# A change to a kernel

A Trainium2 kernel in raw Bass. Each change is traced through the code before it is run; then its result is given, and at the end why.

## The inputs

From the reference program:

~~~python
D_MODEL = 1024
BATCH = 1
SEQ = 1024
DEPTH = 2
DEC_BATCH = 8
DEC_SEQ = 4
PAST_LEN = 2048
PAGE_SIZE = 128
N_EVEN = (DEPTH + 1) // 2
N_ODD = DEPTH // 2
W_CONV = D_MODEL // 2
CONV_WIDTH = 31
N_HEADS = 8
HEAD_DIM = 64
KV_HEADS = 2
GROUP = N_HEADS // KV_HEADS
W_ATTN = N_HEADS * HEAD_DIM
KV_W = 2 * KV_HEADS * HEAD_DIM
CMP_STRIDE = 16
CMP_BLOCK = 2 * CMP_STRIDE
SEL_BLOCK = 64
N_SEL = 16
WINDOW = 512
Q_BLOCK = 128
W_POOL = D_MODEL
POOL_WINDOWS = (2, 4, 8, 16)
N_POOL_GROUPS = 4
POOL_GROUP_W = W_POOL // N_POOL_GROUPS
POOL_MAX = 16
LN_EPS = 1e-5
NEG_INF = -1e30
SEL_FORCE = 1e9
DEEPNORM_ALPHA = (2 * DEPTH) ** 0.25
DEEPNORM_BETA = (8 * DEPTH) ** -0.25
EVEN_SPLITS = (W_CONV, W_CONV, W_CONV, W_ATTN, KV_W, KV_W, KV_W, 3 * N_HEADS, W_ATTN)
E_IN = 3 * W_CONV + 2 * W_ATTN + 3 * KV_W + 3 * N_HEADS
kernel_name = 'hybrid_conv_nsa_pool_decoder_step'
~~~

The reference program's inputs, by name, type and shape:

~~~text
x_prompt: float32 [1, 1024, 1024]
x_sample: float32 [8, 4, 1024]
cache_kv_cmp: float32 [1, 160, 128, 2, 2, 64]
cache_kv_sel: float32 [1, 160, 128, 2, 2, 64]
state_win_kv: float32 [1, 8, 512, 2, 2, 64]
state_conv: float32 [1, 8, 30, 512]
state_pool: float32 [1, 8, 15, 1024]
page_table: int32 [8, 16]
w_in_even: float32 [1, 1024, 3352]
w_cmp: float32 [1, 32, 2, 2, 64]
conv_w: float32 [1, 31, 512]
conv_b: float32 [1, 512]
conv_ln_g: float32 [1, 512]
conv_ln_b: float32 [1, 512]
w_out_even: float32 [1, 1024, 1024]
w_in_odd: float32 [1, 1024, 2048]
w_pool_grp: float32 [1, 4, 256, 256]
pool_scale: float32 [1, 1024]
w_out_odd: float32 [1, 1024, 1024]
ln_g: float32 [2, 1024]
ln_b: float32 [2, 1024]
~~~

## The kernel

This version passes the check below. Parts that the changes do not touch are left out, as marked.

~~~python
from contextlib import ExitStack
import numpy as np
import concourse.bass as bass
from concourse import mybir
F32 = mybir.dt.float32
F32R = mybir.dt.float32r
BF16 = mybir.dt.bfloat16
I32 = mybir.dt.int32
ALU = mybir.AluOpType
ACT = mybir.ActivationFunctionType
AX = mybir.AxisListType.X
P = 128
D = 1024
SEQ = 1024
DB, DS = 8, 4
NSAMP = DB * DS
T = SEQ + NSAMP
CH = T // 3
KT = D // P
NTT = SEQ // P + 1
WC = 512
CW = 31
HD = 64
GROUP = 4
PAST, PAGE = 2048, 128
NPG = PAST // PAGE
CSTR = 16
NCP = SEQ // CSTR - 1
NCS = (PAST + DS) // CSTR - 1
SELB = 64
NBLK = PAST // SELB
NFREE = NBLK - 2
NPICK = 16 - 3
WIN = 512
PMAX = 16
ALPHA = 4.0 ** 0.25
EPS = 1e-5
NEG = -1e30
SCALE = HD ** -0.5
O_VAL, O_GLU, O_AG, O_Q, O_KV, O_G, O_BG = 0, 512, 1024, 1536, 2048, 2816, 2840
E_IN = 3352
UW = CW - 1 + SEQ
US = CW - 1 + DS
VW = PMAX - 1 + SEQ
VS = PMAX - 1 + DS
NM = 26
M_KV, M_Q, M_AG, M_BG = 8, 14, 18, 22
LOW_DVE = (13, 25)
def tok(tt):
    return slice(tt * P, min(tt * P + P, T))
def ntok(tt):
    return min(P, T - tt * P)
def program(nc, x_prompt, x_sample, cache_kv_cmp, cache_kv_sel, state_win_kv, state_conv, state_pool, page_table,
# ... lines 54 to 57 left out
    with ctx:
        ctx.enter_context(nc.allow_non_contiguous_dma("small rows and relayouts"))
        base = (nc.sbuf_base + 31) // 32 * 32
        arena = ctx.enter_context(nc.sbuf_tensor("arena", [P, (206016 + 6368) // 4], F32))
        def at(name, shape, dt, off):
            return nc.alloc_sbuf_tensor_at(name, shape, dt, offset=base + off)
        def sems(*names):
            return [ctx.enter_context(nc.semaphore(n)) for n in names]
        dram = lambda name, shape, dt=F32: nc.dram_tensor(name, shape, dt, kind="Internal").ap()
# ... lines 67 to 69 left out
        PS = ctx.enter_context(nc.psum_tensor("PS", [P, 8, 512], F32))
        XH = at("XH", [P, KT, T], F32R, 0)
        XL = at("XL", [P, KT, T], F32R, 33792)
        XHf, XLf = XH[:].bitcast(F32), XL[:].bitcast(F32)
        Q = at("Q", [P, 4, T], F32, 67584)
        BG = at("BG", [P, 4, T], F32, 84480)
        KV = at("KV", [P, 6, T], F32, 101376)
        U = at("U", [P, 4, UW + DB * US], F32, 126720)
        AG = [at(f"AG{i}", [P, T], F32, o) for i, o in enumerate((126720, 132032, 193632, 197856))]
        Y = at("Y", [P, 4, T], F32, 147936)
        WRAW = at("WRAW", [P, 2, KT, P], F32, 164832)
        WH = at("WH", [P, 2, KT, P], F32R, 173024)
        WL = at("WL", [P, 2, KT, P], F32R, 181216)
        SIG = at("SIG", [P, T], F32, 189408)
        CTMP = at("CTMP", [P, 8, 256], F32, 193632)
        AB = at("AB", [P, 2, 2, 256], F32, 201824)
        WB = at("WB", [P, 32, 256], F32, 67584)
        XC = at("XC", [P, 2, 2048], F32, 147936)
        XIN = at("XIN", [P, 3, D], F32, 101376)
        ROWS = at("ROWS", [34, 512], F32, 101376 + 12288)
        WCR = at("WCR", [32, 256], F32, 101376 + 14336)
        PSR = at("PSR", [8, P], F32, 101376 + 15360)
        STC = at("STC", [120, 2, 512], F32, 101376 + 15872)
        cur = [206528]
        def const(name, shape, dt=F32):
            n = int(np.prod(shape[1:])) * (2 if dt == BF16 else 4)
            t = at(name, shape, dt, cur[0])
            cur[0] += (n + 31) // 32 * 32
            return t
        ident = const("ident", [P, P])
        mask_cmp = const("mask_cmp", [P, 120], BF16)
        meanm = const("meanm", [P, P])
        SM = const("SM", [P, 208])
        ULAST_AT = cur[0]
        ULAST = const("ULAST", [P, 4, 62])
        idxf = const("idxf", [P, 40])
        idx = const("idx", [P, 32], I32)
        GTOK_AT = cur[0]
        GTOK = const("GTOK", [P, NTT, 24])
        KCT = const("KCT", [P, 2, 64])
        STAT = const("STAT", [P, 48])
        EPSC = const("EPSC", [P, 1])
        assert cur[0] <= 206016 + 6368, cur[0]
        VC = at("VC", [64, P], F32, ULAST_AT)
        CWT = SM[:, 0:136].rearrange("p (i k) -> p i k", i=4)
        WCT = SM[:, 136:200].rearrange("p (x j) -> p x j", x=2)
        PSC = SM[:, 200:208]
# ... lines 117 to 135 left out
        UROW = at("UROW", [32, 2, 512], F32, 189408)
        G = at("G", [24, T], F32, 202304)
        SMP = at("SMP", [P, 2, DS, DB], F32, GTOK_AT)
        NSQ = 7
        SQ = at("SQ", [P, NSQ, CH], F32, 136256)
        RSTD = at("RSTD", [P, CH], F32, 136256 + NSQ * CH * 4)
        LN_BANK = ((6, 7, 6), (7, 6, 7))
        TM = at("TM", [P, NTT, 768], F32, 164832)
        def x_rows(tt):
            return xp_rows[tok(tt), :] if tt < NTT - 1 else xs_rows
# ... lines 146 to 165 left out
        def flat(banks):
            return banks.rearrange("p a c -> p (a c)")
        def samples(tile_cols):
            return tile_cols.rearrange("p (b t) -> p b t", b=DB)
# ... lines 170 to 221 left out
        def load_w(sp, m):
            at_col = 0
            for c, n in mm_cols(m):
                sp.dma_start(WRAW[:, m % 2, :, at_col:at_col + n], w_in[:, :, c:c + n]).then_inc(s_raw[m % 2], 16)
                at_col += n
        def low(eng, m):
            n = 24 if m == NM else P
            eng.wait_ge(s_wh, m + 1)
            eng.tensor_tensor(WL[:, m % 2, :, 0:n], WRAW[:, m % 2, :, 0:n], WH[:, m % 2, :, 0:n].bitcast(F32),
                              ALU.subtract).then_inc(s_wl, 1)
        def pool_program(po):
            k = [0]
            def link(ins):
                k[0] += 1
                ins.then_inc(s_pool, 1)
                po.wait_ge(s_pool, k[0])
# ... lines 238 to 247 left out
            def gather(n):
                b, hf = n // 2, n % 2
                if n >= 2:
                    po.wait_ge(s_xcfree, n - 1)
                o = 8 + 8 * hf + b
                po.indirect_dma_start(out=XC[:, n % 2, :], out_offset=None, in_=cmp_halves,
                                      in_offset=bass.IndirectOffsetOnAxis(ap=idx[:, o:o + 1], axis=0))\
                    .then_inc(s_xc[n % 2], 16)
# ... lines 256 to 281 left out
            def high(m):
                act.wait_ge(s_raw[m % 2], raw_need[m])
                if m >= 2:
                    act.wait_ge(s_mm, m - 1)
                n = 24 if m == NM else P
                act.activation(WH[:, m % 2, :, 0:n], WRAW[:, m % 2, :, 0:n], ACT.Copy).then_inc(s_wh, 1)
# ... lines 288 to 324 left out
            def square(n):
                c, i = n // 4, n % 4
                act.wait_ge(s_yc, c + 1)
                if n >= NSQ:
                    act.wait_ge(s_sqr, n - NSQ + 1)
                act.activation(SQ[:, n % NSQ, :], Y[:, i, c * CH:c * CH + CH], ACT.Square).then_inc(s_sq, 1)
            def deviation(c):
                act.wait_ge(s_sqr, 4 * c + 4)
                if c:
                    act.wait_ge(s_yn, 4 * c)
                act.activation(RSTD[:, :], PS[:, LN_BANK[1][c], 0:CH], ACT.Sqrt, bias=EPSC[:, :]).then_inc(s_stdc, 1)
# ... lines 336 to 365 left out
        def dve_program(v):
            k = [0]
            def link(ins):
                k[0] += 1
                ins.then_inc(s_dve, 1)
                v.wait_ge(s_dve, k[0])
# ... lines 372 to 398 left out
            def glu(i):
                v.wait_ge(s_ev, 2 + 2 * i + 2)
                v.tensor_tensor(U[:, i, CW - 1:UW], U[:, i, CW - 1:UW], SIG[:, 0:SEQ], ALU.mult)
                us = samples(U[:, i, UW:])[:, :, CW - 1:US]
                link(v.tensor_tensor(us, us, SIG[:, SEQ:T].rearrange("p (b t) -> p b t", b=DB), ALU.mult))
                v.tensor_copy(ULAST[:, i, 0:CW - 1], U[:, i, SEQ:UW])
                v.tensor_copy(ULAST[:, i, CW - 1:].rearrange("p (b t) -> p b t", b=DB), us).then_inc(s_u, 1)
# ... lines 406 to 490 left out
            for c in range(3):
# ... lines 492 to 494 left out
                for i in range(4):
                    v.tensor_tensor(Y[:, i, cols], Y[:, i, cols], RSTD[:, :], ALU.mult).then_inc(s_yn, 1)
            v.wait_ge(s_gt, 1)
            v.tensor_copy(GTOK[:, 0:8, :], PS[:, 5, 0:192].rearrange("p (t g) -> p t g", g=24))
# ... lines 499 to 503 left out
        def pe_program(pe):
# ... lines 505 to 508 left out
            for x in range(2):
                pe.transpose(PS[:, 7, 136 + 32 * x:168 + 32 * x], WCR[:, x * P:x * P + P], ident[0:32, 0:32])
            pe.transpose(PS[:, 7, 200:208], PSR[:, :], ident[0:8, 0:8]).then_inc(s_small, 1)
            pe.wait_ge(s_stc, 16)
            for a in range(2):
# ... lines 514 to 528 left out
            def product(slot, mcols):
                b0 = 3 * slot
                for kk in range(KT):
                    for n, (w, x) in enumerate(((WH, XH), (WH, XL), (WL, XH))):
                        for c in range(3):
                            ins = pe.matmul(PS[0:mcols, b0 + c, 0:CH], w[:, slot, kk, 0:mcols], x[:, kk, c * CH:(c + 1) * CH],
                                            start=(kk == 0 and n == 0), stop=(kk == KT - 1 and n == 2))
                return ins
            def mean(c):
                if c == 2:
                    pe.wait_ge(s_yc, 1)
                for i in range(4):
                    ins = pe.matmul(PS[:, LN_BANK[0][c], 0:CH], meanm[:, :], Y[:, i, c * CH:(c + 1) * CH], start=(i == 0),
                                    stop=(i == 3))
                ins.then_inc(s_mean, 1)
            def variance(c):
                if c == 0:
                    pe.wait_ge(s_yc, 2)
                elif c == 1:
                    pe.wait_ge(s_yc, 3)
                else:
                    pe.wait_ge(s_stdc, 1)
                for i in range(4):
                    pe.wait_ge(s_sq, 4 * c + i + 1)
                    pe.matmul(PS[:, LN_BANK[1][c], 0:CH], meanm[:, :], SQ[:, (4 * c + i) % NSQ, :], start=(i == 0),
                              stop=(i == 3)).then_inc(s_sqr, 1)
            def one(m):
                pe.wait_ge(s_wl, m + 1)
                pe.wait_ge(s_ev, m + 1)
                product(m % 2, 24 if m == NM else P).then_inc(s_mm, 1)
# ... lines 559 to 571 left out
            pe.wait_ge(s_kct, 2)
            pe.transpose(PS[0:NCP, 6, 0:P], KCT[:, 1, 0:NCP], ident[:, :]).then_inc(s_vct, 1)
            one(24)
            pe.wait_ge(s_vc, 1)
# ... lines 576 to 597 left out
        (s_sc, s_nm, s_exp, s_rc, s_scl, s_tpt, s_pted, s_ptea, s_pv, s_om, s_oh, s_ol) = sems(
            "s_sc", "s_nm", "s_exp", "s_rc", "s_scl", "s_tpt", "s_pted", "s_ptea", "s_pv", "s_om", "s_oh", "s_ol")
        PRS = at("PRS", [P, GROUP, SEQ], F32, 16896)
        PRW = at("PRW", [P, GROUP, WIN + P], F32, 50688)
        PRC = at("PRC", [P, GROUP, 64], F32, 60928)
        PT = at("PT", [P, 2, 512], F32, 61952)
        MASKC = at("MASKC", [P, SEQ], BF16, 200800)
        MASKW = at("MASKW", [P, WIN + P], BF16, 202848)
        NMX, DEN, RCP = (STAT[:, 12 * i:12 * i + 12] for i in range(3))
        CMPB, SELBR, WINB = 0, 1, 2
        UNITS = [(qt, gp, br) for qt in range(SEQ // P) for gp in range(2) for br in (SELBR, WINB, CMPB)]
        NP = 2 * len(UNITS)
        NO = 2 * (SEQ // P)
        QBD = at("QBD", [P, DB, 32], F32, 122496)
        SE = at("SE", [P, 64], F32, 124320)
        GR = SE[:, 0:6].rearrange("p (a c) -> p a c", a=2)
        TCOL = SE[:, 6:7]
# ... lines 615 to 617 left out
        EMX, ENM, EDN, ERC = (SE[:, 27 + 4 * i:31 + 4 * i] for i in range(4))
        TI = at("TI", [P, 8], I32, 124320 + 256)
        NEWM = at("NEWM", [P, 2, NSAMP], F32, 124608)
        PTN = at("PTN", [NSAMP, 2, 64], F32, 124864)
        LOW = at("LOW", [P, 8], F32, 125376)
        GSM = at("GSM", [P, P], F32, 125408)
        KCA = at("KCA", [P, DB, 256], F32, 101376)
        KCB = [at("KCB0", [P, 4, 256], F32, 192480), at("KCB1", [P, 4, 256], F32, 196576)]
        KCTS = at("KCTS", [P, 4, 2, P], F32, 159488)
        LT = at("LT", [P, NFREE, NFREE], F32, 114048)
        RG = at("RG", [P, NFREE, NFREE], F32, 192480)
        RE = at("RE", [P, NFREE, NFREE], F32, 196096)
        RING = at("RING", [P, 2, 4096], F32, 126720)
        KTS = at("KTS", [P, 2, 512], F32, 114048)
        SS = at("SS", [P, PAST + NSAMP], F32, 192480)
        SW = at("SW", [P, WIN + NSAMP], F32, 204128)
        PTS = at("PTS", [P, 16, 64], F32, 159488)
        PTW = at("PTW", [P, 4, 64], F32, 163584)
        M128, PC, PTC, OS = (TM[:, 2 * i:2 * i + 2, 512:640] for i in range(4))
        M32, CNT, SCR = (TM[:, 2 * i:2 * i + 2, 256:288] for i in range(3))
        def window(b):
            return TM[:, 4 * (b % 2):4 * (b % 2) + 4, 0:256]
# ... lines 640 to 645 left out
        def key_tiles(u):
            qt, _, br = UNITS[u]
            return {SELBR: list(range(qt + 1)), WINB: list(range(max(0, qt - 4), qt + 1)), CMPB: [0]}[br]
        def nkeys(u):
            return NCP if UNITS[u][2] == CMPB else P * len(key_tiles(u))
        def banks_each(u):
            return -(-nkeys(u) // 512)
        def probs(u, x, k0, n):
            return {SELBR: PRS, WINB: PRW, CMPB: PRC}[UNITS[u][2]][:, x, k0:k0 + n]
        def mask_of(u):
            qt, _, br = UNITS[u]
            n = nkeys(u)
            if br == CMPB:
                return mask_cmp[:, 56 - 8 * qt:56 - 8 * qt + NCP]
            if br == WINB and qt >= 4:
                return MASKW[:, :]
            return MASKC[:, SEQ - n:SEQ]
        PV_PARTS = 4
        SAMPLE = [(("kca",), 12000, 0)]
        for a in range(2):
            SAMPLE += [(("kct", a), 2500, 600), (("take", ("kct", a)), 700, 0)]
        SAMPLE += [(("csc",), 1300, 1600), (("cmax",), 900, 0), (("cexp",), 1200, 0), (("cnorm",), 1200, 0),
                   (("gs",), 1300, 600), (("take", ("gs",)), 700, 0),
                   (("pct",), 1500, 300), (("take", ("pct",)), 500, 0)]
        SAMPLE += [(("rank", a, n), 2500, 0) for a in range(2) for n in range(3)]
        for gi in range(4):
            for i in range(5):
                for b in (2 * gi, 2 * gi + 1):
                    first = i == 0 and b == 2 * gi
                    SAMPLE += [(("kt", b, i), (24000 if gi else 2500) if first else 1300, 600), (("take", ("kt", b, i)), 700, 0)]
                SAMPLE += [(("sc", gi, i), 1300, 700), (("take", ("sc", gi, i)), 700, 0)]
            SAMPLE += [(("new", gi), 1300, 500), (("take", ("new", gi)), 500, 0),
                       (("low", gi), 900, 0), (("sexp", gi), 800, 0), (("srec", gi), 3000, 0), (("sscale", gi), 400, 0)]
            for i in range(3):
                SAMPLE += [(("pt", gi, i), 1300 if i else 4000, 700), (("take", ("pt", gi, i)), 700, 0)]
            SAMPLE += [(("pv", gi, k), 0 if k else 1300, 1600) for k in range(PV_PARTS)]
            if gi < 3:
                SAMPLE.append((("gather", gi + 1), 0, 0))
            SAMPLE.append((("take", ("pv", gi, PV_PARTS - 1)), 700, 0))
            if gi % 2:
                SAMPLE += [(("ot", gi // 2), 1300, 300), (("take", ("ot", gi // 2)), 500, 0)]
        BANK7 = [x[1] for x, _, _ in SAMPLE if x[0] == "take"]
        BANK7.insert(2, ("csc",))
        filled = {x: n + 1 for n, x in enumerate(BANK7)}
        def emptied(x):
            if x == ("csc",):
                return s_cex, 2
            return s_xe, filled[x] - (filled[x] > filled[("csc",)])
        ORDER = []
        turn_unit, unit_last_turn, scores_end = [], {}, {}
        todo = [(u, i) for u in range(len(UNITS)) for i in range(len(key_tiles(u)))]
        at_ns, pair, since, later, to_exp, to_rcp, scaled = 0, 0, 0, [], [], [], -1
        nxt_sample, sample_at = 0, SAMPLE[0][1]
        LAG = 5000
        while pair < NP or todo or nxt_sample < len(SAMPLE):
            if pair == NP and not todo:
                at_ns = max(at_ns, sample_at)
            while nxt_sample < len(SAMPLE) and sample_at <= at_ns:
                x, _, cost = SAMPLE[nxt_sample]
                ORDER.append(x)
                at_ns += cost
                nxt_sample += 1
# ... lines 708 to 725 left out
            else:
                ORDER.append(("S", pair))
                at_ns += nkeys(pair // 2) * 2 + 150
                if pair % 2:
# ... lines 730 to 733 left out
                turned_branch = False
            ORDER += [("E", p) for p in exp_now] + [("C", p) for p in rcp_now]
            scaled = max([scaled] + rcp_now)
            if pair == NP and to_exp:
                ORDER += [("C", p) for p in to_rcp] + [("E", NP - 1), ("C", NP - 1)]
                scaled, to_exp, to_rcp = NP - 1, [], []
            ORDER += later
            later = [("O", u // 3)] if turned_branch else []
            if pair == NP and not todo:
                ORDER.append(("F",))
        NB = 4
        row_bank, row_waits, holder, nxt = [], [], {}, 0
        for j in range(2 * NP):
            n = banks_each(j // 4)
            nxt = (nxt + n - 1) // n * n % NB
            row_waits.append(max(holder.get(nxt + i, -1) for i in range(n)))
            row_bank.append(nxt)
            for i in range(n):
                holder[nxt + i] = j
            nxt = (nxt + n) % NB
        def scores_of(p, h):
            u, b0 = p // 2, row_bank[2 * p + h]
            return flat(PS[:, b0:b0 + banks_each(u), :])[:, 0:nkeys(u)]
        def stat(p, h):
            return 2 * (p % 6) + h
        def evac_count(t):
            return (s_pted, t // 2 + 1) if t % 2 == 0 else (s_ptea, t // 2 + 1)
        def rows_of(b):
            return slice(32 * (b % 4), 32 * (b % 4) + 32)
        def grp_rows(gi):
            return slice(64 * (gi % 2), 64 * (gi % 2) + 64)
        def pe_attention(pe):
            pending = [None]
            def values(t, u, i):
                qt, gp, br = UNITS[u]
                pe.wait_ge(*evac_count(t))
                first = br == SELBR and i == 0
                n = 2 * qt + gp
                if first and n:
                    pe.wait_ge(s_om, n)
                kt = key_tiles(u)[i]
                for h in range(2):
                    hb = HD * h
                    v, rows = {SELBR: (TM[:, kt, 384 + hb:384 + hb + HD], P), WINB: (TM[:, kt, 640 + hb:640 + hb + HD], P),
                               CMPB: (VC[0:NCP, hb:hb + HD], NCP)}[br]
                    ins = pe.matmul(PS[hb:hb + HD, 6, 256 * gp:256 * gp + 256], v, PT[0:rows, t % 2, 256 * h:256 * h + 256],
                                    start=first, stop=(br == CMPB))
                ins.then_inc(s_pv, 1)
            def flush():
                if pending[0]:
                    values(*pending[0])
                pending[0] = None
            def bank7_free(x):
                if filled[x] > 1:
                    pe.wait_ge(*emptied(BANK7[filled[x] - 2]))
            def sample(x):
                if x[0] == "kct":
                    bank7_free(x)
                    pe.wait_ge(s_kc, x[1] + 1)
                    for j in range(4):
                        ins = pe.transpose(PS[:, 7, j * P:j * P + NCS], KCA[0:NCS, 4 * x[1] + j, 0:P], ident[0:NCS, 0:NCS])
                    ins.then_inc(s_xf, 1)
                elif x[0] == "csc":
                    bank7_free(x)
                    pe.wait_ge(s_qbd, 1)
                    for b in range(DB):
                        ins = pe.matmul(PS[rows_of(b), 7, b // 4 * P:b // 4 * P + NCS], QBD[:, b, :], KCTS[:, b % 4, b // 4, 0:NCS],
                                        start=True, stop=True)
                    ins.then_inc(s_xf, 1)
# ... lines 803 to 873 left out
                elif x[0] == "ot":
                    bank7_free(x)
                    pe.transpose(PS[:, 7, 0:P], OS[:, x[1], :], ident[:, :]).then_inc(s_xf, 1)
            pe.wait_ge(s_stdc, 3)
            pe.wait_ge(s_gtok, 1)
            pe.wait_ge(s_tm, NTT)
            for ev in ORDER:
                if ev[0] == "S":
                    p = ev[1]
                    u = p // 2
                    qt, gp, br = UNITS[u]
                    g = 2 * gp + p % 2
                    k0, nk = P * key_tiles(u)[0], nkeys(u)
                    for b in range(0, nk, 512):
                        w = min(512, nk - b)
                        for h in range(2):
                            hb, j = HD * h, 2 * p + h
                            if b == 0 and row_waits[j] >= 0:
                                pe.wait_ge(s_exp, row_waits[j] + 1)
                            keys = {SELBR: KV[hb:hb + HD, 2, :], WINB: KV[hb:hb + HD, 4, :], CMPB: KCT[hb:hb + HD, 0, :]}[br]
                            ins = pe.matmul(PS[:, row_bank[j] + b // 512, 0:w], Q[hb:hb + HD, g, tok(qt)],
                                            keys[:, k0 + b:k0 + b + w], start=True, stop=True)
                            if b + w == nk:
                                ins.then_inc(s_sc, 1)
                    flush()
                elif ev[0] == "T":
                    _, t, u, i = ev
                    pe.wait_ge(s_scl, 4 * u + 4)
                    cols = NCP if UNITS[u][2] == CMPB else P
                    if t >= 2:
                        pe.wait_ge(*evac_count(t - 2))
                    for h in range(2):
                        for gl in range(2):
                            c = 256 * h + P * gl
                            ins = pe.transpose(PS[0:cols, 4 + t % 2, c:c + P], probs(u, 2 * gl + h, i * P, cols), ident[:, :])
                    ins.then_inc(s_tpt, 1)
                    flush()
                    pending[0] = (t, u, i)
                elif ev[0] == "F":
                    flush()
                else:
                    sample(ev)
        def evacuate_turn(eng, copy, t, u, sem):
            eng.wait_ge(s_tpt, t + 1)
            if t >= 2:
                eng.wait_ge(s_pv, t - 1)
            rows = NCP if UNITS[u][2] == CMPB else P
            copy(PT[0:rows, t % 2, :], PS[0:rows, 4 + t % 2, :]).then_inc(sem, 1)
        def act_attention(act):
            copy = lambda o, i: act.activation(o, i, ACT.Copy)
            act.wait_ge(s_al, 4)
            def exponential(p):
                u = p // 2
                if u >= 3:
                    act.wait_ge(s_tpt, unit_last_turn[u - 3] + 1)
                for h in range(2):
                    c = stat(p, h)
                    act.wait_ge(s_nm, 2 * p + h + 1)
                    act.activation(probs(u, 2 * (p % 2) + h, 0, nkeys(u)), scores_of(p, h), ACT.Exp, bias=NMX[:, c:c + 1],
                                   scale=-1.0, accum_out=DEN[:, c:c + 1]).then_inc(s_exp, 1)
            def sample(x):
                if x[0] == "cexp":
                    act.wait_ge(s_stored, 1)
                    for a in range(2):
                        act.wait_ge(s_cnm, a + 1)
                        act.activation(PC[:, a, 0:NCS], PS[:, 7, a * P:a * P + NCS], ACT.Exp, bias=ENM[:, a:a + 1], scale=SCALE,
                                       accum_out=EDN[:, a:a + 1]).then_inc(s_cex, 1)
                elif x[0] == "sexp":
                    gi = x[1]
                    r = grp_rows(gi)
                    act.wait_ge(s_snm, gi + 1)
                    for i, t in enumerate((SS, SW)):
                        act.activation(t[r, :], t[r, :], ACT.Exp, bias=ENM[r, 2 + i:3 + i], scale=-1.0,
                                       accum_out=EDN[r, 2 + i:3 + i]).then_inc(s_eex, 1)
                elif x[0] == "take" and x[1][0] in ("kct", "pct", "kt", "pt"):
                    x = x[1]
                    act.wait_ge(s_xf, filled[x] - len([y for y in BANK7[:filled[x]] if y[0] == "pv"]))
                    if x[0] == "kct":
                        ins = copy(KCTS[:, :, x[1], 0:NCS], PS[:, 7, :].rearrange("p (b n) -> p b n", b=4)[:, :, 0:NCS])
                    elif x[0] == "pct":
                        ins = copy(PTC[:, :, :], PS[:, 7, 0:2 * P].rearrange("p (a r) -> p a r", a=2))
                    elif x[0] == "kt":
                        act.wait_ge(s_rank, 2)
                        ins = copy(KTS[:, x[1] % 2, :], PS[:, 7, :])
                    elif x[2] < 2:
                        ins = copy(PTS[:, 8 * x[2]:8 * x[2] + 8, :], PS[:, 7, :].rearrange("p (j r) -> p j r", j=8))
                    else:
                        copy(PTW[:, :, :], PS[:, 7, 0:256].rearrange("p (j r) -> p j r", j=4))
                        ins = copy(PTN[:, :, :], PS[0:NSAMP, 7, 256:384].rearrange("p (j r) -> p j r", j=2))
                    ins.then_inc(s_xe, 1)
            for ev in ORDER:
                if ev[0] == "E":
                    exponential(ev[1])
                elif ev[0] == "T":
                    if ev[1] % 2:
                        evacuate_turn(act, copy, ev[1], ev[2], s_ptea)
                else:
                    sample(ev)
        def dve_attention(v, link):
            def recip(p):
                c = stat(p, 0)
                d = DEN[:, c:c + 2]
                v.wait_ge(s_exp, 2 * p + 2)
                if UNITS[p // 2][2] == CMPB:
                    link(v.tensor_scalar(d, d, 1e-30, None, ALU.max))
                v.reciprocal(RCP[:, c:c + 2], d).then_inc(s_rc, 1)
            def lowest(out, in0, mask, acc):
                return v.tensor_tensor_reduce(out=out, in0=in0, in1=mask, scale=-SCALE, scalar=1e27, op0=ALU.add, op1=ALU.min,
                                              accum_out=acc)
            def sample(x):
                if x[0] == "kca":
                    v.wait_ge(s_kab, 16 * 5)
                    for a in range(2):
                        k = KCA[0:NCS, 4 * a:4 * a + 4, :]
                        v.tensor_tensor(k, k, KCB[a][0:NCS, :, :], ALU.add).then_inc(s_kc, 1)
                    v.wait_ge(s_kc, 2)
                elif x[0] == "cmax":
                    v.wait_ge(s_stored, 1)
                    v.memset(PC[:, :, NCS:P], 0.0)
                    v.wait_ge(s_xf, filled[("csc",)])
                    for a in range(2):
                        link(v.tensor_reduce(EMX[:, a:a + 1], PS[:, 7, a * P:a * P + NCS], AX, ALU.max))
                        v.tensor_scalar(ENM[:, a:a + 1], EMX[:, a:a + 1], -SCALE, None, ALU.mult).then_inc(s_cnm, 1)
                elif x[0] == "cnorm":
                    for a in range(2):
                        v.wait_ge(s_cex, a + 1)
                        link(v.reciprocal(ERC[:, a:a + 1], EDN[:, a:a + 1]))
                        v.tensor_scalar(PC[:, a, 0:NCS], PC[:, a, 0:NCS], ERC[:, a:a + 1], None, ALU.mult).then_inc(s_pcn, 1)
                elif x == ("take", ("gs",)):
                    v.wait_ge(s_gr, 32)
                    link(v.memset(M32[:, :, :], 0.0))
                    v.wait_ge(s_xf, filled[("gs",)])
                    for a in range(2):
                        ins = v.tensor_reduce(SCR[:, a, :], PS[:, 7, a * P:a * P + P].rearrange("p (k e) -> p k e", e=4)[:, :, 0:3],
                                              AX, ALU.add)
                    ins.then_inc(s_xe, 1)
                    for a in range(2):
                        v.tensor_scalar(PC[:, a, :], PC[:, a, :], GR[:, a, 0:1], None, ALU.mult).then_inc(s_pcg, 1)
                    v.wait_ge(s_pcg, 2)
                elif x[0] == "rank":
                    _, a, n = x
                    me = SCR[:, a, 1:1 + NFREE].unsqueeze(2).to_broadcast([P, NFREE, NFREE])
# ... lines 1016 to 1029 left out
                elif x[0] == "low":
                    gi = x[1]
                    r = grp_rows(gi)
                    v.wait_ge(*emptied(("new", gi)))
                    v.tensor_reduce(ENM[r, 2:3], LOW[r, 0:5], AX, ALU.min)
                    v.tensor_reduce(ENM[r, 3:4], LOW[r, 5:7], AX, ALU.min).then_inc(s_snm, 1)
                elif x[0] == "srec":
                    r = grp_rows(x[1])
                    v.wait_ge(s_eex, 2 * x[1] + 2)
                    v.reciprocal(ERC[r, 2:4], EDN[r, 2:4]).then_inc(s_ern, 1)
                elif x[0] == "take" and x[1][0] in ("sc", "new", "pv", "ot"):
# ... lines 1041 to 1043 left out
                    if x[0] == "pv":
                        v.wait_ge(s_pvb, gi + 1)
                        v.tensor_copy(OS[r, a, :], PS[r, 7, 0:P]).then_inc(s_xe, 1)
                        return
                    v.wait_ge(s_xf, filled[x] - len([y for y in BANK7[:filled[x]] if y[0] == "pv"]))
                    if x[0] == "sc" and x[2] < 4:
                        i = x[2]
# ... lines 1051 to 1060 left out
                    else:
                        a = x[1]
                        for h in range(2):
                            hb = HD * h
                            o = BG[hb:hb + HD, :, SEQ + 16 * a:SEQ + 16 * a + 16].rearrange("p g (b t) -> p b g t", t=DS)
                            src = PS[hb:hb + HD, 7, 0:P].rearrange("p (b h g t) -> p b h g t", b=4, h=2, g=GROUP)[:, :, h]
                            ins = v.tensor_tensor(o, src, o, ALU.mult)
                        ins.then_inc(s_xe, 1)
            v.wait_ge(s_masks, 1)
            for ev in ORDER:
# ... lines 1071 to 1079 left out
                    if ev[1] % 2 == 0:
                        evacuate_turn(v, v.tensor_copy, ev[1], ev[2], s_pted)
                elif ev[0] == "O":
                    qt, gp = ev[1] // 2, ev[1] % 2
                    o = BG[:, 2 * gp:2 * gp + 2, tok(qt)]
                    v.wait_ge(s_pv, unit_last_turn[3 * ev[1] + 2] + 1)
                    v.tensor_tensor(o, PS[:, 6, 256 * gp:256 * gp + 256].rearrange("p (g t) -> p g t", g=2), o, ALU.mult)\
                        .then_inc(s_om, 1)
                else:
                    sample(ev)
            v.wait_ge(s_om, NO)
            v.wait_ge(*emptied(BANK7[-1]))
            v.sem_inc(s_done_attn, 1)
        (s_masks,) = sems("s_masks")
        def pool_attention(po, link):
            def gather(b):
                po.indirect_dma_start(out=RING[:, b % 2, :], out_offset=None, in_=sel_chunks,
                                      in_offset=bass.IndirectOffsetOnAxis(ap=idx[:, 24 + b:25 + b], axis=0))\
                    .then_inc(s_ring[b % 2], 16)
# ... lines 1099 to 1152 left out
        def dve_sample_early(v, link):
# ... lines 1154 to 1165 left out
            new = NEWM[:, :, :].rearrange("p a (b t) -> p (a b) t", t=DS)
            v.tensor_tensor(new, new, NM4.unsqueeze(1).to_broadcast([P, 2 * DB, DS]), ALU.add).then_inc(s_qbd, 1)
            v.wait_ge(s_qbd, 1)
        (s_iota,) = sems("s_iota")
# ... lines 1170 to 1189 left out
        def act_join(act):
            act.wait_ge(s_sc, 2 * NP)
            act_out_weights(act, 0, range(4))
            act.wait_ge(s_done_attn, 1)
            for tt in range(NTT):
                act.activation(XH[:, 4:8, tok(tt)], BG[:, :, tok(tt)], ACT.Copy).then_inc(s_oh, 1)
            act.wait_ge(s_ol, NTT)
            act_out_weights(act, 0, range(4, KT))
        def dve_join(v):
            def low(tt):
                v.wait_ge(s_oh, tt + 1)
                v.tensor_tensor(XL[:, 4:8, tok(tt)], BG[:, :, tok(tt)], XHf[:, 4:8, tok(tt)], ALU.subtract).then_inc(s_ol, 1)
            dve_out_weight(v, 1)
            low(0)
            dve_out_weight(v, 3)
            for tt in range(1, NTT):
                low(tt)
            dve_out_weight(v, 5)
            dve_out_weight(v, 7)
        WOH = at("WOH", [P, KT, D], F32R, 67584)
        WOL = at("WOL", [P, KT, D], F32R, 101376)
        WOR = [at("WOR0", [P, 4, D], F32, 134144), at("WOR1", [P, 4, D], F32, 139520)]
        XR = [at("XR0", [P, 2, D], F32, 150528), at("XR1", [P, 2, D], F32, 155904)]
        R = [at("R0", [P, 3, D], F32, 134144), at("R1", [P, 3, D], F32, 139520)]
        GB = at("GB", [P, 2, D], F32, 189408)
        BST = at("BST", [P, 2, 16], F32, 197600)
        names = ("wor0", "wor1", "wor2", "wor3", "woh", "wol", "wod", "gb", "xr0", "xr1", "y", "res", "var", "std", "nrm", "aff", "xt",
                 "xh", "xl", "st0", "st1", "st2", "rq")
        OUT = dict(zip(names, sems(*[f"s_o_{n}" for n in names])))
        LEFT = dict(wor0=48, wor1=48, wor2=48, wor3=48, woh=KT, wol=KT // 2, gb=32, xr0=16 * 5, xr1=16 * 4, y=NTT, res=NTT, var=NTT, std=NTT,
                    nrm=NTT, aff=NTT, xt=0, xh=0, xl=0, st0=48, st1=48, st2=48, rq=NTT)
        def wait_out(eng, layer, name, value):
            eng.wait_ge(OUT[name], value + (LEFT[name] if layer else 0))
        def wait_wol(eng, layer, kk):
            if layer:
                wait_out(eng, 1, "wol", kk + 1)
            else:
                eng.wait_ge(OUT[("wol", "wod")[kk % 2]], kk // 2 + 1)
        x1_rows = lambda tt: x1_dram[tok(tt), :]
        y_rows = lambda tt: y_prompt[0][tok(tt), :] if tt < NTT - 1 else y_sample.rearrange("b t d -> (b t) d")
        RES_IN = (x_rows, x1_rows)
        RES_OUT = (x1_rows, y_rows)
        W_OUT = (w_out_even[0], w_out_odd[0])
# ... lines 1233 to 1251 left out
        def sp_out_tiles(sp, layer):
            s = OUT
            for tt in range(NTT):
                n = ntok(tt)
                if tt + 2 < NTT:
                    wait_out(sp, layer, "res", tt + 1)
                    sp.dma_start(XR[layer][0:ntok(tt + 2), tt % 2, :], RES_IN[layer](tt + 2)).then_inc(s[f"xr{tt % 2}"], 16)
                wait_out(sp, layer, "aff", tt + 1)
                sp.dma_start(RES_OUT[layer](tt), R[layer][0:n, tt % 3, :]).then_inc(s[f"st{tt % 3}"], 16)
        def sp_out_end(sp, layer):
            for i in range(3):
                wait_out(sp, layer, f"st{i}", 16 * (NTT // 3))
        def act_out_weights(act, layer, kks=range(KT)):
            s = OUT
            for kk in kks:
                extra = kk // 4 if layer == 0 else 0
                wait_out(act, layer, f"wor{kk % 4}", 16 * (kk // 4 + 1 + extra))
                act.activation(WOH[:, kk, :], WOR[layer][:, kk % 4, :], ACT.Copy).then_inc(s["woh"], 1)
        def dve_out_weight(v, kk):
            wait_out(v, 0, "woh", kk + 1)
            v.tensor_tensor(WOL[:, kk, :], WOR[0][:, kk % 4, :], WOH[:, kk, :].bitcast(F32), ALU.subtract).then_inc(OUT["wod"], 1)
        def pool_out_weights(po, layer):
            s = OUT
            for kk in (range(KT) if layer else range(0, KT, 2)):
                wait_out(po, layer, "woh", kk + 1)
                if layer and kk:
                    po.wait_ge(s_ml, kk)
                po.tensor_tensor(WOL[:, kk, :], WOR[layer][:, kk % 4, :], WOH[:, kk, :].bitcast(F32), ALU.subtract)\
                    .then_inc(s["wol"], 1)
        def pe_out(pe, layer):
            s = OUT
            def turn(tt):
                n = ntok(tt)
                wait_out(pe, layer, "aff", tt + 1)
                if tt >= 2:
                    wait_out(pe, layer, "xl", 2 * (tt - 1))
                for hf in range(2):
                    for j in range(4):
                        ins = pe.transpose(PS[:, 4 + 2 * (tt % 2) + hf, j * P:j * P + n],
                                           R[layer][0:n, tt % 3, (4 * hf + j) * P:(4 * hf + j + 1) * P], ident[0:n, 0:n])
                    ins.then_inc(s["xt"], 1)
# ... lines 1293 to 1311 left out
        def dve_out(v, link, layer):
            s = OUT
            def low(tt):
                n = ntok(tt)
                for hf in range(2):
                    wait_out(v, layer, "xh", 2 * tt + hf + 1)
                    v.tensor_tensor(XL[:, 4 * hf:4 * hf + 4, tok(tt)],
                                    PS[:, 4 + 2 * (tt % 2) + hf, :].rearrange("p (k t) -> p k t", k=4)[:, :, 0:n],
                                    XHf[:, 4 * hf:4 * hf + 4, tok(tt)], ALU.subtract).then_inc(s["xl"], 1)
            for tt in range(NTT):
# ... lines 1322 to 1334 left out
                link(v.bn_aggr(st[:, 12:14], st[:, 0:12].rearrange("p (a c) -> p a c", a=2)))
                v.tensor_scalar(st[:, 14:15], st[:, 13:14], EPS, None, ALU.add).then_inc(s["var"], 1)
                if layer == 0 and tt >= 3:
                    low(tt - 3)
# ... lines 1339 to 1346 left out
            def high(tt):
                n = ntok(tt)
                for hf in range(2):
                    wait_out(act, layer, "xt", 2 * tt + hf + 1)
                    act.activation(XH[:, 4 * hf:4 * hf + 4, tok(tt)],
                                   PS[:, 4 + 2 * (tt % 2) + hf, :].rearrange("p (k t) -> p k t", k=4)[:, :, 0:n],
                                   ACT.Copy).then_inc(s["xh"], 1)
# ... lines 1354 to 1362 left out
        def pool_out(po, layer):
            s = OUT
            wait_out(po, layer, "gb", 32)
            for tt in range(NTT):
                r = R[layer][0:ntok(tt), tt % 3, :]
                wait_out(po, layer, "nrm", tt + 1)
                po.tensor_tensor(r, r, GB[0:ntok(tt), 0, :], ALU.mult).then_inc(s["rq"], 1)
                wait_out(po, layer, "rq", tt + 1)
                po.tensor_tensor(r, r, GB[0:ntok(tt), 1, :], ALU.add).then_inc(s["aff"], 1)
        V = at("V", [P, KT, VW + DB * VS], F32, 67584)
        GT = at("GT", [P, KT, T], F32, 105696)
        SA = at("SA", [P, VW + DB * VS], F32, 139488)
        SB = at("SB", [P, VW + DB * VS], F32, 144256)
        GRAW = at("GRAW", [P, 8, 256], F32, 149056)
        VLAST = at("VLAST", [P, KT, 47], F32, 157248)
        STP = at("STP", [120, D], F32, 197728)
        VROW = at("VROW", [NSAMP, 2, D], F32, 197728)
        GH = at("GH", [P, 8, 256], F32R, 173024)
        GL = at("GL", [P, 8, 256], F32R, 181216)
        RT = at("RT", [P, 16], F32, 158784)
        RTI = at("RTI", [P, 16], F32, 158848)
# ... lines 1384 to 1390 left out
        def load_w2(sp, m):
            sp.dma_start(WRAW[:, m % 2, :, :], w_in2[:, :, m * P:m * P + P]).then_inc(s_raw2[m % 2], 16)
# ... lines 1393 to 1454 left out
            def high(m):
                act.wait_ge(s_raw2[m % 2], 16 * (m // 2 + 1))
                if m >= 2:
                    act.wait_ge(s_mm2, m - 1)
                act.activation(WH[:, m % 2, :, :], WRAW[:, m % 2, :, :], ACT.Copy).then_inc(s_wh2, 1)
# ... lines 1460 to 1491 left out
        def pool_mixer_weights(po):
            for m in range(2):
                po.wait_ge(s_wh2, m + 1)
                po.tensor_tensor(WL[:, m, :, :], WRAW[:, m, :, :], WH[:, m, :, :].bitcast(F32), ALU.subtract).then_inc(s_wl2, 1)
            pool_out(po, 0)
            for m in range(2, NM2):
                po.wait_ge(s_wh2, m + 1)
                po.tensor_tensor(WL[:, m % 2, :, :], WRAW[:, m % 2, :, :], WH[:, m % 2, :, :].bitcast(F32),
                                 ALU.subtract).then_inc(s_wl2, 1)
            po.wait_ge(s_gh, 1)
            po.tensor_tensor(GL[:, :, :], GRAW[:, :, :], GH[:, :, :].bitcast(F32), ALU.subtract).then_inc(s_gl, 1)
# ... lines 1503 to 1561 left out
        def sp_late(sp):
            sp_sample(sp)
            sp.wait_ge(s_pvb, DB // 2)
            sp_out_loads(sp, 0)
            sp_mixer(sp)
            sp_out_end(sp, 0)
            sp.wait_ge(s_d, KT)
            sp.wait_ge(s_gl, 1)
            sp_out_loads(sp, 1)
            sp_out_tiles(sp, 1)
            sp_out_end(sp, 1)
        (s_done_attn,) = sems("s_done_attn")
        def pool_late(po, link):
            pool_sample_early(po, link)
            pool_attention(po, link)
            pool_out_weights(po, 0)
            pool_mixer_weights(po)
            pool_out_weights(po, 1)
            pool_out(po, 1)
        def act_late(act):
            act_attention(act)
            act_join(act)
            act_mixer(act)
            act_out(act, 1)
        def dve_late(v, link):
            dve_sample_early(v, link)
            dve_attention(v, link)
            dve_join(v)
            dve_out(v, link, 0)
            dve_mixer(v, link)
            dve_out(v, link, 1)
        def pe_late(pe):
            pe_attention(pe)
            pe.wait_ge(s_done_attn, 1)
            pe_out(pe, 0)
            pe_mixer(pe)
            pe.wait_ge(s_ml, KT)
            pe_out(pe, 1)
        block = ctx.enter_context(nc.Block())
        @block.sync
        def _(sp):
            sp_program(sp)
        @block.gpsimd
        def _(po):
            pool_program(po)
        @block.scalar
        def _(act):
            act_program(act)
        @block.vector
        def _(v):
            dve_program(v)
        @block.tensor
        def _(pe):
            pe_program(pe)
_INS = ['x_prompt', 'x_sample', 'cache_kv_cmp', 'cache_kv_sel', 'state_win_kv', 'state_conv', 'state_pool', 'page_table',
        'w_in_even', 'w_cmp', 'conv_w', 'conv_b', 'conv_ln_g', 'conv_ln_b', 'w_out_even', 'w_in_odd', 'w_pool_grp',
        'pool_scale', 'w_out_odd', 'ln_g', 'ln_b']
_OUTS = [(1, SEQ, D), (DB, DS, D),
         (1, 1, SEQ, 2, 2, HD), (1, 1, SEQ, 2, 2, HD), (1, 1, WIN, 2, 2, HD), (1, 1, CW - 1, WC), (1, 1, PMAX - 1, D),
         (1, DB, DS, 2, 2, HD), (1, DB, DS, 2, 2, HD), (1, DB, WIN, 2, 2, HD), (1, DB, CW - 1, WC), (1, DB, PMAX - 1, D)]
def kernel(**inputs):
# ... lines 1623 to 1626 left out
    for name in _INS:
        a = np.ascontiguousarray(inputs[name])
        arrays["in_" + name] = a
        args.append(nc.dram_tensor("in_" + name, a.shape, mybir.dt.from_np(a.dtype), kind="ExternalInput").ap())
    for i, shape in enumerate(_OUTS):
        args.append(nc.dram_tensor(f"out_{i}", shape, F32, kind="ExternalOutput").ap())
# ... lines 1633 to 1636 left out
~~~

## The check

Each version is built for the chip and then run in the instruction-level simulator with its race detector on. The run must end, and the outputs must be finite and agree with the reference within bounds. A version can fail by a data race, a semaphore race, a deadlock, NaN or inf, wrong values, a read of memory that it has not written, or a refusal by the build. The simulator fills memory that was never written with NaN and refuses most reads of bytes that still belong to an earlier tile.

## Change 1, to the kernel above

~~~diff
--- before.py
+++ after.py
@@ -663,27 +663,26 @@
         PV_PARTS = 4
         SAMPLE = [(("kca",), 12000, 0)]
         for a in range(2):
-            SAMPLE += [(("kct", a), 2500, 600), (("take", ("kct", a)), 700, 0)]
-        SAMPLE += [(("csc",), 1300, 1600), (("cmax",), 900, 0), (("cexp",), 1200, 0), (("cnorm",), 1200, 0),
-                   (("gs",), 1300, 600), (("take", ("gs",)), 700, 0),
-                   (("pct",), 1500, 300), (("take", ("pct",)), 500, 0)]
-        SAMPLE += [(("rank", a, n), 2500, 0) for a in range(2) for n in range(3)]
+            SAMPLE += [(("kct", a), 1000 if a else 2000, 600), (("take", ("kct", a)), 0, 0)]
+        SAMPLE += [(("csc",), 1000, 1600), (("cmax",), 0, 0), (("cexp",), 0, 0), (("cnorm",), 0, 0),
+                   (("gs",), 4000, 600), (("take", ("gs",)), 0, 0), (("pct",), 1500, 300), (("take", ("pct",)), 0, 0)]
+        SAMPLE += [(("rank", a, n), 2000, 0) for a in range(2) for n in range(3)]
         for gi in range(4):
             for i in range(5):
                 for b in (2 * gi, 2 * gi + 1):
                     first = i == 0 and b == 2 * gi
-                    SAMPLE += [(("kt", b, i), (24000 if gi else 2500) if first else 1300, 600), (("take", ("kt", b, i)), 700, 0)]
-                SAMPLE += [(("sc", gi, i), 1300, 700), (("take", ("sc", gi, i)), 700, 0)]
-            SAMPLE += [(("new", gi), 1300, 500), (("take", ("new", gi)), 500, 0),
-                       (("low", gi), 900, 0), (("sexp", gi), 800, 0), (("srec", gi), 3000, 0), (("sscale", gi), 400, 0)]
+                    SAMPLE += [(("kt", b, i), (16000 if gi else 2000) if first else 1000, 600), (("take", ("kt", b, i)), 0, 0)]
+                SAMPLE += [(("sc", gi, i), 1000, 700), (("take", ("sc", gi, i)), 0, 0)]
+            SAMPLE += [(("new", gi), 1000, 500), (("take", ("new", gi)), 0, 0),
+                       (("low", gi), 0, 0), (("sexp", gi), 500, 0), (("srec", gi), 2500, 0), (("sscale", gi), 0, 0)]
             for i in range(3):
-                SAMPLE += [(("pt", gi, i), 1300 if i else 4000, 700), (("take", ("pt", gi, i)), 700, 0)]
-            SAMPLE += [(("pv", gi, k), 0 if k else 1300, 1600) for k in range(PV_PARTS)]
+                SAMPLE += [(("pt", gi, i), 1000 if i else 2500, 700), (("take", ("pt", gi, i)), 0, 0)]
+            SAMPLE += [(("pv", gi, k), 100 if k else 1000, 1600) for k in range(PV_PARTS)]
             if gi < 3:
                 SAMPLE.append((("gather", gi + 1), 0, 0))
-            SAMPLE.append((("take", ("pv", gi, PV_PARTS - 1)), 700, 0))
+            SAMPLE.append((("take", ("pv", gi, PV_PARTS - 1)), 0, 0))
             if gi % 2:
-                SAMPLE += [(("ot", gi // 2), 1300, 300), (("take", ("ot", gi // 2)), 500, 0)]
+                SAMPLE += [(("ot", gi // 2), 1000, 300), (("take", ("ot", gi // 2)), 0, 0)]
         BANK7 = [x[1] for x, _, _ in SAMPLE if x[0] == "take"]
         BANK7.insert(2, ("csc",))
         filled = {x: n + 1 for n, x in enumerate(BANK7)}
@@ -741,6 +740,7 @@
             later = [("O", u // 3)] if turned_branch else []
             if pair == NP and not todo:
                 ORDER.append(("F",))
+        ORDER += later
         NB = 4
         row_bank, row_waits, holder, nxt = [], [], {}, 0
         for j in range(2 * NP):
@@ -769,14 +769,14 @@
                 pe.wait_ge(*evac_count(t))
                 first = br == SELBR and i == 0
                 n = 2 * qt + gp
-                if first and n:
-                    pe.wait_ge(s_om, n)
+                if first and n >= 2:
+                    pe.wait_ge(s_om, n - 1)
                 kt = key_tiles(u)[i]
                 for h in range(2):
                     hb = HD * h
                     v, rows = {SELBR: (TM[:, kt, 384 + hb:384 + hb + HD], P), WINB: (TM[:, kt, 640 + hb:640 + hb + HD], P),
                                CMPB: (VC[0:NCP, hb:hb + HD], NCP)}[br]
-                    ins = pe.matmul(PS[hb:hb + HD, 6, 256 * gp:256 * gp + 256], v, PT[0:rows, t % 2, 256 * h:256 * h + 256],
+                    ins = pe.matmul(PS[hb:hb + HD, 5 + gp, 0:256], v, PT[0:rows, t % 2, 256 * h:256 * h + 256],
                                     start=first, stop=(br == CMPB))
                 ins.then_inc(s_pv, 1)
             def flush():
@@ -900,12 +900,12 @@
                     _, t, u, i = ev
                     pe.wait_ge(s_scl, 4 * u + 4)
                     cols = NCP if UNITS[u][2] == CMPB else P
-                    if t >= 2:
-                        pe.wait_ge(*evac_count(t - 2))
+                    if t:
+                        pe.wait_ge(*evac_count(t - 1))
                     for h in range(2):
                         for gl in range(2):
                             c = 256 * h + P * gl
-                            ins = pe.transpose(PS[0:cols, 4 + t % 2, c:c + P], probs(u, 2 * gl + h, i * P, cols), ident[:, :])
+                            ins = pe.transpose(PS[0:cols, 4, c:c + P], probs(u, 2 * gl + h, i * P, cols), ident[:, :])
                     ins.then_inc(s_tpt, 1)
                     flush()
                     pending[0] = (t, u, i)
@@ -918,7 +918,7 @@
             if t >= 2:
                 eng.wait_ge(s_pv, t - 1)
             rows = NCP if UNITS[u][2] == CMPB else P
-            copy(PT[0:rows, t % 2, :], PS[0:rows, 4 + t % 2, :]).then_inc(sem, 1)
+            copy(PT[0:rows, t % 2, :], PS[0:rows, 4, :]).then_inc(sem, 1)
         def act_attention(act):
             copy = lambda o, i: act.activation(o, i, ACT.Copy)
             act.wait_ge(s_al, 4)
@@ -934,8 +934,8 @@
             def sample(x):
                 if x[0] == "cexp":
                     act.wait_ge(s_stored, 1)
+                    act.wait_ge(s_cnm, 1)
                     for a in range(2):
-                        act.wait_ge(s_cnm, a + 1)
                         act.activation(PC[:, a, 0:NCS], PS[:, 7, a * P:a * P + NCS], ACT.Exp, bias=ENM[:, a:a + 1], scale=SCALE,
                                        accum_out=EDN[:, a:a + 1]).then_inc(s_cex, 1)
                 elif x[0] == "sexp":
@@ -992,8 +992,9 @@
                     v.memset(PC[:, :, NCS:P], 0.0)
                     v.wait_ge(s_xf, filled[("csc",)])
                     for a in range(2):
-                        link(v.tensor_reduce(EMX[:, a:a + 1], PS[:, 7, a * P:a * P + NCS], AX, ALU.max))
-                        v.tensor_scalar(ENM[:, a:a + 1], EMX[:, a:a + 1], -SCALE, None, ALU.mult).then_inc(s_cnm, 1)
+                        ins = v.tensor_reduce(EMX[:, a:a + 1], PS[:, 7, a * P:a * P + NCS], AX, ALU.max)
+                    link(ins)
+                    v.tensor_scalar(ENM[:, 0:2], EMX[:, 0:2], -SCALE, None, ALU.mult).then_inc(s_cnm, 1)
                 elif x[0] == "cnorm":
                     for a in range(2):
                         v.wait_ge(s_cex, a + 1)
@@ -1083,7 +1084,7 @@
                     qt, gp = ev[1] // 2, ev[1] % 2
                     o = BG[:, 2 * gp:2 * gp + 2, tok(qt)]
                     v.wait_ge(s_pv, unit_last_turn[3 * ev[1] + 2] + 1)
-                    v.tensor_tensor(o, PS[:, 6, 256 * gp:256 * gp + 256].rearrange("p (g t) -> p g t", g=2), o, ALU.mult)\
+                    v.tensor_tensor(o, PS[:, 5 + gp, 0:256].rearrange("p (g t) -> p g t", g=2), o, ALU.mult)\
                         .then_inc(s_om, 1)
                 else:
                     sample(ev)
~~~

### Trace

1. Hunks in order.
- SAMPLE: only delays change (second tuple entry), including `("pv", gi, k), 100 if k else 1000`. Entry order and costs are kept. This shifts where sample events fall in ORDER.
- `ORDER += later` after the loop: a leftover `("O", ...)` event is kept.
- `values`: wait becomes `s_om >= n - 1` for n >= 2. The output moves from bank 6, columns 256*gp, to bank 5+gp, columns 0:256.
- "T": all turns go to bank 4, waiting on `evac_count(t - 1)`.
- `evacuate_turn`: reads bank 4.
- `cexp`: one wait, `s_cnm >= 1`, before both exponentials.
- `cmax`: two reduces, one link, one `tensor_scalar` over two columns, one s_cnm increment.
- "O": reads bank 5+gp.

2. SAMPLE order. BANK7 is collected from the "take" entries, then csc is inserted at 2. Entry order is unchanged, so BANK7 = kct0, kct1, csc, gs, pct, ... and `filled` is as before: kct0 1, kct1 2, csc 3, gs 4. The s_xe arithmetic in `emptied` therefore still holds. With zero delay the chain csc, cmax, cexp, cnorm lies back to back. PE issues csc, DVE waits s_xf 3, ACT waits s_cnm, DVE waits s_cex. Each waits on an event earlier in ORDER, so the chain only stalls and cannot close a cycle.

3. Do pv parts spaced by 100 break an accumulation? Formerly zero delays could place the four parts together; now an S or T can sit between them. Those write banks 0..3 (row_bank with NB = 4), bank 4, and, by flush, banks 5 and 6. The Trainium skill (PSUM page) says a first matmul clears bits only over its own 2 KiB bank and quadrants. The DVE take reads `PS[r, 7, 0:P]`, so the pv result is in bank 7, which no interposed event touches. The pv body itself is in left-out lines.

4. Can the new delays place E before a T it needs? `exponential` for u >= 3 waits for unit u-3's last turn. The choice between S and T sits partly in left-out lines 708 to 725, and at_ns feeds it. The printed lines show no fault; the point stays unseen.

5. The last O. Suppose samples are exhausted when the last turn is emitted. That iteration sets later = [("O", 15)], appends ("F",), and the loop ends. The new line places O 15 after F. PE's F flushes the last values, DVE's O waits `s_pv >= unit_last_turn[47] + 1`, and s_om reaches NO = 16. Without the line, `v.wait_ge(s_om, NO)` would never pass. If the loop has a tail, O 15 is emitted there. The assignment on the tail path is left out; a `later` not emptied there would repeat O on each tail trip. No printed line shows one.

6. Bank 5+gp by hand. n = 0 (qt 0, gp 0): bank 5, no wait. n = 1: bank 6, no wait. n = 2: bank 5, wait s_om 1, so O 0 has finished reading bank 5. n = 3: bank 6, wait s_om 2, so O 1 is done. n = 9: bank 6, wait 8, so O 7 is done. n = 15: bank 6, wait 14, so O 13 is done. DVE increments s_om in event order, so value n-1 names O(n-2). While PE writes bank 5+gp, the one O that may be unread is n-1, in the other bank. This closes on `pe.wait_ge(s_om, n - 1)`, with no collision.

7. Accumulation in those banks. For each n the first SELBR turn has `start=first`: h = 0 clears partitions 0..63, h = 1 clears 64..127, which are separate quadrants. WINB and CMPB turns add. Nobody else shown writes bank 5 or 6 during attention, now that T has left bank 5.

8. Earlier contents of bank 5. DVE copies `PS[:, 5, 0:192]` into GTOK before attention, and further lines (499 to 503) are left out. PE enters with `pe.wait_ge(s_gtok, 1)`. Moreover, the first values call follows T 0, which waits `s_scl >= 4`. Bank 6 held LN means and variance 1; `pe.wait_ge(s_stdc, 3)` covers variance 1 directly. Mean 2 must have been read before its squares (s_yc 3), which variance 2 needs. Closed.

9. Bank 4 reuse. T 0: no wait, writes bank 4 as before. T 1: waits evac_count(0) = s_pted 1. T 2: evac_count(1) = s_ptea 1. T 7: evac_count(6) = s_pted 4. Every T waits for the evacuation of the immediately preceding fill; older ones were waited for by earlier T's on the in-order PE. DVE or ACT reads bank 4 only after `s_tpt >= t + 1`, and the next write waits for its completion. No two engines meet there.

10. Does the tighter wait deadlock? Evacuation t-1 waits s_tpt t (T t-1 issued) and s_pv >= t-2, which is values(t-3). PE issues T(t-3), holds it pending, and flushes it at the next S or at T(t-2). Both are before T t. For t = 5: evac 4 needs s_pv 3 = values 2, flushed no later than after T 3, before PE blocks on T 5. Values(t-1) flushed after T t waits evac t-1, already met.

11. O blocking DVE before an evacuation PE needs? O for a unit ending at turn t is appended after the following iteration's S or T. If that is T(t+1), DVE has processed whichever of evac t and evac t+1 is the even one before O. PE does T(t+1) after evac t, flushes values(t), and s_pv becomes t+1, which is what O waits for. No cycle. PE skips E, C and O because they match no branch in the printed part of `sample`.

12. PT reuse. PT has slots t % 2; evacuate still waits s_pv t-1 before overwriting slot t % 2. Unchanged and sound: values(t-2) read it.

13. cmax. Reduces for a = 0 and 1 write EMX[:,0] and EMX[:,1]; only the second is linked. Is the first landed when `tensor_scalar` reads EMX[:,0:2]? The Trainium skill (VectorE page) warns that draining alone does not make same-engine data visible, and says a semaphore or one intervening DVE op removes the stale read. Here the a = 0 value has both: the a = 1 reduce stands between, and the link waits for that later instruction in a strict FIFO. `glu` has the same shape: its unlinked first product is read by the ULAST copy after the linked second. Closed.

14. cexp. s_cnm now totals 1, and ACT waits 1. That increment follows both reduces, so ACT's reads of bank 7 begin after DVE has finished reading it. ENM[:,0:2] is written in one op, both biases included. ENM is SE columns 31..34 and EMX 27..30, disjoint. s_cex still counts 2, so `emptied(csc)` and cnorm hold. The memset of PC columns NCS:P is disjoint from ACT's 0:NCS.

15. After attention. pe_out writes banks 4..7 only after s_done_attn, which follows s_om 16 and the last bank 7 release. Bank 4's last evacuation was waited for by its values call.

16. Weighing. No fault was found in the printed lines. The riskiest new access is values writing bank 5+gp with the looser s_om wait, closed by `pe.wait_ge(s_om, n - 1)`; next is the single bank 4, closed by `evac_count(t - 1)`. Residual doubt is the scheduler's left-out branch under the new delays, where a deadlock would be the failure. The forecast is a pass.

Verdict before the run: it passes the check (chance of passing: 84 in 100).

### Result

The version passed the check. It also gave the right result on a Trainium2 chip.

## Why change 1 passed

A near version deadlocked:

~~~text
DeadlockException: Deadlock detected!
simulate(): machine quiescent with 18 timeline(s) still parked — deadlock:
  core 0 I-2250: parked on SemWait { wait: SyncWait { sync_type: semaphore, id: 238, ant_name: Some("s_done_attn"), wait_mode: sem_ge_imm, wait_value: Some(1), wait_reg: None }, receive_overhead_ns: 8 }
  core 0 I-307: parked on SemWait { wait: SyncWait { sync_type: semaphore, id: 238, ant_name: Some("s_done_attn"), wait_mode: sem_ge_imm, wait_value: Some(1), wait_reg: None }, receive_overhead_ns: 0 }
[cut]
~~~

From that version to this one:

~~~diff
--- before.py
+++ after.py
@@ -741,4 +741,5 @@
             if pair == NP and not todo:
                 ORDER.append(("F",))
+        ORDER += later
         NB = 4
         row_bank, row_waits, holder, nxt = [], [], {}, 0
~~~

The easiest place to break is the end of the ORDER loop. An output product is queued one iteration late: `later = [("O", u // 3)] if turned_branch else []` is flushed only by the next iteration's `ORDER += later`. The loop stops when pairs, turns and samples are all used up. Change 1 shortens most of the sample delays (`gs` and the later `pv` parts get longer ones), and the samples are then exhausted by the time the last branch is turned: otherwise `later` would be empty after the loop and the added line would change nothing. No iteration then follows, and `("O", 15)` stays in `later`.

The added `ORDER += later` after the loop emits it. It comes after `("F",)`, whose flush on the tensor engine raises s_pv far enough for that product to start. s_om then reaches NO = 16.

The near version differs only by that line. Without it s_om stops at 15, `v.wait_ge(s_om, NO)` never passes, and `v.sem_inc(s_done_attn, 1)` is never reached. The message fits: I-2250 and I-307 are parked on s_done_attn >= 1. The parked s_om wait would be in the cut part, but the one differing line can add only an O event left in `later`, so the missing event is what stopped the near version.

The rule is in the code: every counted increment must have an event. The other new sharing is ordered too: `pe.wait_ge(s_om, n - 1)` for banks 5 and 6, `evac_count(t - 1)` for bank 4.

The trace in hindsight. The forecast was right. Step 5 decided it: it supposed the samples exhausted at the last turn, and showed that the new line emits O 15, that s_om then reaches 16, and that without it "would never pass". The near version's deadlock agrees. Step 16 ranked the bank 5 and 6 access as riskiest, whereas the run shows the event list's tail was the place that had actually broken. Steps 4 and 5 rested partly on the left-out scheduler branch, step 3 on the unseen pv body, step 8 on left-out GTOK lines, and step 11 on unseen branches of `sample`. The simulator pass settles the doubts about ORDER under these delays, including a repeated O, for this build; the given chip result was right as well.

To carry over. When retuning the delays of a build-time event scheduler that queues events one iteration late, check that the list is flushed after the loop, and count the emitted events against the final semaphore wait (here 16 O events against NO).
